# A change to a kernel

A Trainium2 kernel in raw Bass. Each change is traced through the code before it is run; then its result is given, and at the end why.

## The inputs

From the reference program:

~~~python
D_MODEL = 1024
BATCH = 1
SEQ = 512
DEPTH = 1
GRID_W = 64
CTX_LEN = 256
N_MIXERS = 2
N_A_LAYERS = (DEPTH + N_MIXERS - 1) // N_MIXERS
N_B_LAYERS = DEPTH // N_MIXERS
POOL_WINDOWS = (2, 4, 8, 16)
POOL_GROUPS = 4
POOL_GROUP_DIM = D_MODEL // POOL_GROUPS
NA_HEADS = 16
NA_HEAD_DIM = D_MODEL // NA_HEADS
WIN_H = 8
WIN_W = 16
COL_BAND = 2 * WIN_W
D_FF = 2816
CONV_W = 3
ADA_CHUNKS = 6
EPS = 1e-6
NEG_INF = -1e30
DEPTH_2 = 2
N_GDN_LAYERS = (DEPTH_2 + N_MIXERS - 1) // N_MIXERS
N_GLA_LAYERS = DEPTH_2 // N_MIXERS
CHUNK = 64
CONV_K = 4
GDN_HEADS = 8
GDN_DK = 128
GDN_DV = 256
GDN_KEY = GDN_HEADS * GDN_DK
GDN_VAL = GDN_HEADS * GDN_DV
GDN_QKV = 2 * GDN_KEY + GDN_VAL
GDN_IN = GDN_QKV + GDN_VAL + 2 * GDN_HEADS
GLA_HEADS = 4
GLA_DK = 128
GLA_DV = 256
GLA_KEY = GLA_HEADS * GLA_DK
GLA_VAL = GLA_HEADS * GLA_DV
GLA_RANK = 16
GLA_GATE_NORM = 16.0
GLA_IN = 2 * GLA_KEY + 2 * GLA_VAL + GLA_RANK
DEEP_ALPHA = (2.0 * DEPTH_2) ** 0.25
LN_EPS = 1e-5
RMS_EPS = 1e-6
def setup_inputs(seed=0):
    out = dict(first_inputs(seed))
    for name, value in second_inputs(seed + 1).items():
        if name != "x":
            out[name + "_2"] = value
    return out
def setup_inputs(seed=0):
    import zlib
    import numpy as np
    out = dict(_drawn_inputs(seed))
    spreads = {}
    factors = {'mix_pre_g': 3.259,
     'mix_post_g': 3.391,
     'ffn_pre_g': 2.707,
     'ffn_post_g': 3.387,
     'ffn_conv_b': 6.656,
     'gdn_norm_w_2': 8.0,
     'gla_b_gk_2': 6.773,
     'gla_norm_w_2': 8.0}
    for name, (base, spread) in spreads.items():
        noise = np.random.default_rng([zlib.crc32(name.encode()), seed]).standard_normal(out[name].shape)
        drawn = base * np.exp(spread * noise) if base else spread * noise
        out[name] = __import__('jax').numpy.asarray(drawn.astype(out[name].dtype))
    for name, factor in factors.items():
        out[name] = (out[name] * factor).astype(out[name].dtype)
    return out
~~~

## The kernel

This version passes the check below. Parts that the changes do not touch are left out, as marked.

~~~python
import concourse.bass as bass
from concourse import mybir
from concourse.alu_op_type import AluOpType as ALU
from contextlib import ExitStack
P = 128
T, D = 512, 1024
TT, KD = T // P, D // P
DFF = 2816
FC = DFF // P
POOL_GROUPS, POOL_WINDOWS = 4, (2, 4, 8, 16)
GDIM = D // POOL_GROUPS
BAND = P + 16
H, DK, DV = 8, 128, 256
LH = 4
UNIT = 2048
UC = UNIT // KD
LEVELS = 7
EPS, LN_EPS = 1e-6, 1e-5
ALPHA = 4.0 ** 0.25
GATE_NORM = 16.0
KEY_SCALE = DK ** -0.5
UP, DOWN = 2 * DFF // UC, DFF // (UNIT // D * P)
U_UP, U_DOWN = 0, UP
U_GIN = U_DOWN + DOWN
GIN_QK, GIN_V, GIN_GATE = 2 * H * DK // UC, H * DV // UC, H * DV // UC
U_GOUT = U_GIN + GIN_QK + GIN_V + GIN_GATE
GOUT = H * DV // (2 * P)
U_LIN = U_GOUT + GOUT
LIN_QK, LIN_V, LIN_GATE = 2 * LH * DK // UC, LH * DV // UC, LH * DV // UC
U_LOUT = U_LIN + LIN_QK + LIN_V + LIN_GATE
LOUT = LH * DV // (2 * P)
# ... lines 32 to 38 stand in the diff
def band_start(tt):
    return max(P * tt - 8, 0)
def band_cols(tt):
    return min(P * tt + P + 8, T) - band_start(tt)
def build(nc, a, out, debug=None):
    f32, f32r, u32 = mybir.dt.float32, mybir.dt.float32r, mybir.dt.uint32
    ACT = mybir.ActivationFunctionType
    KB = 1024
# ... lines 47 to 55 left out
    PH = XTL0 + 16 * KB
    def at(name, offset, shape, dt=f32):
        return nc.alloc_sbuf_tensor_at(name, [P, *shape], dt, offset=offset)
# ... lines 59 to 63 left out
    ones = at("ones", CONST + 5824, [8])
# ... lines 65 to 67 left out
    stat = at("stat", CONST + 7328, [8, 8])
    glast_exp = at("glast_exp", CONST + 7584, [LH, TT])
    raw = at("raw", RAW0, [2, UNIT])
    wh = at("wh", WH0, [2, UNIT], f32r)
    wl = at("wl", WL0, [2, UNIT], f32r)
    xres = at("xres", XRES0, [TT, D])
    xth = at("xth", XTH0, [KD, T], f32r)
    xtl = at("xtl", XTL0, [KD, T], f32r)
    xn = at("xn", XTH0, [TT, D])
    rows = at("rows", XTL0, [4, P])
    pooled = at("pooled", XTL0, [KD, T])
    pool_scale_row = at("pool_scale_row", PH, [D])
    g1_row = at("g1_row", PH + 4 * KB, [D])
    post1_row = at("post1_row", PH + 8 * KB, [D])
    ada_part = at("ada_part", PH + 12 * KB, [2, 512])
    post2_row = at("post2_row", PH + 16 * KB, [D])
# ... lines 84 to 90 stand in the diff
    cond_cols = at("cond_cols", CONST + 5920, [6, KD])
    mod_cols = at("mod_cols", CONST + 5920 + 192, [4, KD])
    group_rows = at("group_rows", CONST + 5920 + 320, [8])
    SH1, SC1, SH2, SC2, PRE1, PRE2 = range(6)
    conv_out = at("conv_out", PH, [2, 2, T])
    act_parts_h = at("act_parts_h", PH + 24 * KB, [4, T], f32r)
    act_parts_l = at("act_parts_l", PH + 32 * KB, [4, T], f32r)
    acts = at("acts", PH + 48 * KB, [FC, T])
    junk_f = at("junk_f", PH + 8 * KB, [D])
    f_scaled = at("f_scaled", PH + 48 * KB, [TT, D])
# ... lines 101 to 149 left out
    with ExitStack() as ctx:
        ps = ctx.enter_context(nc.psum_tensor("ps", [P, 8, 512], f32))
        made = {}
        def S(name):
            if name not in made:
                made[name] = ctx.enter_context(nc.semaphore(name))
            return made[name]
# ... lines 157 to 159 left out
        w_used = S("w_used")
        ada_full = [S(f"ada_full{s}") for s in range(ADA_SLOTS)]
        def bank2(b):
            return ps[:, b:b + 2, :].rearrange("p b n -> p (b n)")
# ... lines 164 to 167 left out
        def tok(i):
            return slice(i * P, (i + 1) * P)
        def cell(c):
            return c % TT, c // TT
        def cell_bank(m):
            return (4, 5, 7)[m % 3]
        def piece_bank(p):
# ... lines 175 to 180 stand in the diff
            nc.tensor.matmul(o, lh, rh, start=first, stop=False)
            nc.tensor.matmul(o, lh, rl, start=False, stop=False)
            return nc.tensor.matmul(o, ll, rh, start=False, stop=last)
        block = ctx.enter_context(nc.Block())
        @block.sync
        def _(sp):
            def unit(u, src):
                slot, view = src
                sp.dma_start(raw[:, slot, :].rearrange("p (k n) -> p k n", k=view.shape[1]), view)\
# ... lines 190 to 194 left out
            ada_v = cols(a["ada_w"][0], UC)
            w_up = a["ffn_w_up"][0].rearrange("(k p) (c u n) -> c u p k n", p=P, c=2, n=UC)
            w_down = a["ffn_w_down"][0].rearrange("(u k p) n -> u p k n", p=P, k=2)
            w_gin = cols(a["gdn_w_in_2"][0][:, 0:UC * (U_GOUT - U_GIN)], UC)
            w_gout = a["gdn_w_out_2"][0].rearrange("(u k p) n -> u p k n", p=P, k=2)
            w_lin = cols(a["gla_w_in_2"][0][:, 0:UC * (U_LOUT - U_LIN)], UC)
            w_lout = a["gla_w_out_2"][0].rearrange("(u k p) n -> u p k n", p=P, k=2)
            def ada_unit(u):
                if u >= ADA_SLOTS:
                    sp.wait_ge(S("ada_used"), u - ADA_SLOTS + 1)
# ... lines 205 to 210 stand in the diff
            for u in range(4):
# ... lines 212 to 221 stand in the diff
            for u in range(18, 20):
                ada_unit(u)
            unit(1, (1, w_up[1, 0]))
            for u in range(20, ADA):
                ada_unit(u)
            with sp.Fori(1, UP // 2) as i:
                for s in range(2):
                    sp.wait_ge(unit_split, i * 2 + s - 1)
                    unit(None, (s, one(w_up[s], i)))
            def stream(first, n, view):
                with sp.Fori(0, n // 2) as i:
                    for s in range(2):
                        sp.wait_ge(unit_split, first + i * 2 + s - 1)
                        unit(None, ((first + s) % 2, one(view, i * 2 + s)))
                if n % 2:
                    sp.wait_ge(unit_split, first + n - 2)
                    unit(None, ((first + n - 1) % 2, view[n - 1]))
            stream(U_DOWN, DOWN, w_down)
            def gin_unit(n):
                sp.wait_ge(unit_split, U_GIN + n - 1)
# ... lines 242 to 244 left out
            sp.wait_ge(S("neg_done"), 8)
            for b in range(4):
                sp.dma_start(row_order(diag_in[b]), diag_block(neg, b)).then_inc(S("diag_moved"), 16)
            sp.wait_ge(S("diag_moved"), 64)
            sp.dma_start(diag[:].rearrange("p r c -> p (r c)"), diag_in.rearrange("b q r c -> (b q) (r c)")).then_inc(S("diag_read"), 16)
            for n in range(8, 12):
                gin_unit(n)
            sp.wait_ge(S("diag_done"), 2 * 30 + 1)
            sp.dma_start(diag_out.rearrange("b q r c -> (b q) (r c)"), diag[:].rearrange("p r c -> p (r c)")).then_inc(S("diag_moved"), 16)
            sp.wait_ge(S("diag_moved"), 80)
            sp.wait_ge(S("tinv_zero"), 1)
            for b in range(4):
                sp.dma_start(diag_block(tinv, b), row_order(diag_out[b])).then_inc(S("diag_read"), 16)
            for n in range(12, 19):
                gin_unit(n)
            sp.wait_ge(S("u_mm"), H)
            for tt in range(TT):
                sp.dma_start(xres[:, tt, :], x_spill[tt * P:(tt + 1) * P, :]).then_inc(S("x_in"), 16)
# ... lines 263 to 267 left out
            for tt in range(TT):
                sp.wait_ge(S("ln2_done"), tt + 1)
                sp.dma_start(out[0, tt * P:(tt + 1) * P, :], xres[:, tt, :]).then_inc(S("out_written"), 16)
            sp.wait_ge(S("out_written"), 16 * TT)
        @block.gpsimd
        def _(pool):
            nc.gpsimd.memset(ones[:], 1.0).then_inc(S("prepared"), 1)
            nc.gpsimd.memset(group_rows[:], 0.0).then_inc(S("prepared"), 1)
            pool.wait_ge(S("prepared"), 2)
            for c in range(4):
                nc.gpsimd.memset(group_rows[32 * c:32 * c + 1, :], 1.0).then_inc(S("prepared"), 1)
# ... lines 279 to 296 left out
        def _(act):
            def high(u, s, nth):
                act.wait_ge(raw_full[s], (nth + 1) * 16)
                if not (isinstance(u, int) and u < 2):
                    act.wait_ge(w_used, u - 1)
                nc.scalar.activation(wh[:, s, :], raw[:, s, :], ACT.Copy).then_inc(hi_done, 1)
# ... lines 303 to 317 left out
            def parts_high(stage, tt, b):
                act.wait_ge(S("turned"), (stage + 1) * TT + tt + 1)
                nc.scalar.activation(xth[:, :, tt * P:(tt + 1) * P],
                                     bank2(b).rearrange("p (k n) -> p k n", n=P), ACT.Copy).then_inc(S("parts_hi"), 1)
            def layer_norm_sums(first):
                for tt in range(TT + 1):
                    if tt < TT:
                        act.wait_ge(S("ln_sum"), first + tt + 1)
# ... lines 326 to 330 left out
                    if tt < TT:
                        act.wait_ge(S("ln_mean"), first + tt + 1)
# ... lines 333 to 335 left out
            def row(dst, src, name):
                act.dma_start(dst, src.partition_broadcast(P)).then_inc(S(name), 16)
# ... lines 338 to 345 left out
            cb = a["ffn_conv_b"][0].rearrange("(k n) -> k n", n=P)
            nch = 2 * FC
            act.dma_start(rows[0:2 * nch, 1, :], cw[0:2 * nch, :]).then_inc(S("rows_in"), 16)
            act.dma_start(rows[0:nch, 2, :], cw[2 * nch:3 * nch, :]).then_inc(S("rows_in"), 16)
            act.dma_start(rows[nch:2 * nch, 2, :], cb).then_inc(S("rows_in"), 16)
            act.dma_start(rows[:, 3, :], a["gdn_conv_w_2"][0].rearrange("j (k n) -> (j k) n", n=P)).then_inc(S("rows_in"), 16)
# ... lines 352 to 357 stand in the diff
            root(stat[:, 0, 0:TT])
            act.wait_ge(S("inverse_done"), 1)
            for tt in range(TT):
                nc.scalar.activation(xn[:, tt, :], xres[:, tt, :], ACT.Copy, scale=stat[:, 0, tt:tt + 1]).then_inc(S("xn_done"), 1)
            for cb in range(KD):
                act.wait_ge(S("pool_mm"), POOL_GROUPS + cb + 1)
                act.wait_ge(S("cols_done"), 4)
                nc.scalar.activation(pooled[:, cb, :], ps[:, 4 + cb % 4, :], ACT.Copy).then_inc(S("pooled_done"), 1)
            act.wait_ge(S("mods_done"), 2)
            act.wait_ge(S("pooled_done"), KD)
            for cb in range(KD):
                nc.scalar.activation(pooled[:, cb, :], pooled[:, cb, :], ACT.Copy, scale=mod_cols[:, SC1, cb:cb + 1])\
                    .then_inc(S("pooled_done"), 1)
            def norm_square(what, tt):
                act.wait_ge(S("y_mm") if what == "y" else S("x1_done"), tt + 1)
                square_sum(junk[:], bank2(4 + 2 * (tt % 2)) if what == "y" else xres[:, tt, :],
                           stat[:, 1 if what == "y" else 2, tt:tt + 1])
            def norm_root(what, tt):
                root(stat[:, 1 if what == "y" else 2, tt:tt + 1])
                if what == "u":
                    act.wait_ge(S("inverse_done"), 2 + NORM_ORDER.index((what, tt)))
# ... lines 379 to 404 stand in the diff
            with act.Fori(0, UP // 2) as i:
                for s in range(2):
                    high_at(U_UP + 2, i, s)
                    for sub in range(2):
                        chunk = i * 2 + sub + s * FC
                        if sub == 0:
                            act.wait_ge(S("up_half"), i * 2 + s + 1)
                        else:
                            act.wait_ge(w_used, i * 2 + s + 1)
                        act.wait_ge(S("act_done"), i * 2 + sub + 1)
                        act.wait_ge(S("cols_done"), 3)
                        nc.scalar.activation(conv_out[:, s, sub, :], ps[:, 2 * s + sub, :], ACT.Identity,
                                             scale=conv_taps[:, 0, ds(chunk + 2 * FC, 1)],
                                             bias=conv_taps[:, 1, ds(chunk + 2 * FC, 1)]).then_inc(S("conv_mid"), 1)
                    if s == 0:
                        for sub in range(2):
                            act.wait_ge(S("conv_done"), i * 4 + sub + 5)
# ... lines 422 to 439 left out
            for tt in range(TT):
                act.dma_start(x_spill[tt * P:(tt + 1) * P, :], xres[:, tt, :]).then_inc(S("x_spilled"), 16)
# ... lines 442 to 445 left out
            def conv_first(n, sub):
# ... lines 447 to 449 left out
                else:
                    act.wait_ge(w_used, U_GIN + n + 1)
# ... lines 452 to 454 left out
                act.wait_ge(S("cols_done"), 3)
                ch = (8, 0, 16)[min(n // 4, 2)] + 2 * (n % 4 if n < 8 else n - 8) + sub
                nc.scalar.activation(conv_v[:, sub, :], ps[:, piece_bank(piece), :], ACT.Copy,
                                     scale=gdn_taps[:, 3, ch:ch + 1]).then_inc(S("tap3"), 1)
# ... lines 459 to 482 left out
            nc.scalar.activation(ba_cols[0:2 * H, :], ps[0:2 * H, 7, :], ACT.Copy).then_inc(S("ba_exp"), 1)
            conv_first(0, 0)
            act.wait_ge(S("ba_ready"), 1)
            nc.scalar.activation(ba_tmp[:, 0], ba_tmp[:, 0], ACT.Exp, scale=-1.0).then_inc(S("ba_exp"), 1)
# ... lines 487 to 506 left out
            def first(n):
# ... lines 508 to 632 left out
            nc.scalar.activation(gk_low[0:16, :], ps[0:16, 0, :], ACT.Copy).then_inc(S("gk_low_done"), 1)
            def qk_unit(j):
                u = U_LIN + j
                high(u + 2, u % 2, (u + 2) // 2)
                act.wait_ge(w_used, u + 1)
                dst = (qg if j < LIN_QK // 2 else kg)[:, 2 * (j % 2):2 * (j % 2) + 2, :]
                nc.scalar.activation(dst, ps[:, 2 * (j % 2):2 * (j % 2) + 2, :], ACT.Copy,
                                     scale=KEY_SCALE if j < LIN_QK // 2 else 1.0).then_inc(S("lqk_done"), 1)
            qk_unit(0)
            for h in range(LH):
                act.wait_ge(S("gk_mm"), h + 1)
                nc.scalar.activation(zg[:, h, :], ps[:, 4 + h, :], ACT.Identity, bias=bgk_norm[:, h:h + 1]).then_inc(S("gk_z"), 1)
# ... lines 645 to 647 left out
            nc.scalar.activation(eg2[:], eg2[:], ACT.Ln, bias=1.0).then_inc(S("gk_exp"), 1)
# ... lines 649 to 651 left out
            nc.scalar.activation(eg2[:], eg2[:], ACT.Exp, scale=1.0 / GATE_NORM).then_inc(S("kd_exp"), 1)
            nc.scalar.activation(glast_exp[:], bg[:].rearrange("p h (t c) -> p h t c", c=P)[:, :, :, P - 1], ACT.Exp,
                                 scale=1.0 / GATE_NORM).then_inc(S("kd_exp"), 1)
            for j in range(LIN_V + LIN_GATE):
                u = U_LIN + LIN_QK + j
                if j >= 1:
                    act.wait_ge(S("lev_diff"), j)
                    nc.scalar.activation(eg2[:], eg2[:], ACT.Exp, scale=1.0 / GATE_NORM).then_inc(S("lev_exp"), 1)
# ... lines 660 to 665 left out
                act.wait_ge(w_used, u + 1)
                src = bank2(2 * (j % 2)).rearrange("p (t n) -> p t n", n=UC)
                if j < LIN_V:
                    nc.scalar.activation(vg[:, :, j, :], src, ACT.Copy).then_inc(S("lv_done"), 1)
# ... lines 670 to 672 left out
            nc.scalar.activation(eg2[:], bg[:], ACT.Exp, scale=1.0 / GATE_NORM).then_inc(S("qe_exp"), 1)
# ... lines 674 to 684 left out
        def _(v):
            V = nc.vector
            seen = {}
            def own(name):
                seen[name] = seen.get(name, 0) + 1
                v.wait_ge(S(name), seen[name])
            roots = [0]
            def inv_root(x, total, eps, count):
                v.wait_ge(S("squares_summed"), count)
                V.tensor_scalar(x, x, 1.0 / total, eps, ALU.mult, ALU.add).then_inc(S("mean_done"), 1)
                inverse(x)
            def inverse(x):
# ... lines 697 to 699 left out
                own("inverse_done")
            def parts_low(stage, tt, b):
                v.wait_ge(S("parts_hi"), stage * TT + tt + 1)
                cols = slice(tt * P, (tt + 1) * P)
                V.tensor_tensor(xtl[:, :, cols], bank2(b).rearrange("p (k n) -> p k n", n=P),
                                xth[:, :, cols].bitcast(f32), ALU.subtract).then_inc(S("parts_lo"), 1)
            v.wait_ge(S("rows_turned"), 1)
            v.wait_ge(S("c_silu"), 1)
            V.tensor_copy(bgk_norm[:], ps[:, 6, KD:KD + LH + DV // P]).then_inc(S("cols_done"), 1)
            V.tensor_copy(conv_taps[:].rearrange("p a n -> p (a n)"), ps[:, 7, 16:16 + 8 * FC]).then_inc(S("cols_done"), 1)
            V.tensor_copy(gdn_taps[:].rearrange("p a n -> p (a n)"), ps[:, 7, 16 + 8 * FC:16 + 8 * FC + P]).then_inc(S("cols_done"), 1)
# ... lines 711 to 716 stand in the diff
                    V.tensor_copy(band_sum[:, g, :], ps[:, 4 + g, :]).then_inc(S("cols_done"), 1)
            def ada_half(j, half, b):
                v.wait_ge(S("ada_used"), 4 * j + 2 * half + 2)
                if j >= 1:
                    v.wait_ge(S("mod_mm"), j)
                V.tensor_copy(ada_part[:, half, :], ps[:, b + half, :]).then_inc(S("ada_summed"), 1)
            def mod_col(j, b, which, gain=None):
                v.wait_ge(S("mod_mm"), j + 1)
                out, bias = mod_cols[:, which, :], cond_cols[:, which, :]
# ... lines 726 to 744 stand in the diff
                              bank2(4 + 2 * (tt % 2)).rearrange("p (k n) -> p k n", n=P)).then_inc(S("turned_out"), 1)
            inv_root(stat[:, 0, 0:TT], D, EPS, TT)
            band_sums()
# ... lines 748 to 754 stand in the diff
            ada_half(1, 0, 0)
# ... lines 756 to 783 stand in the diff
            turned_out(2)
            turned_out(3)
            ada_half(4, 1, 0)
            mod_col(4, 3, SC2, PRE2)
            v.sem_inc(S("conv_done"), 4)
            v.sem_inc(S("act_done"), 2)
# ... lines 790 to 803 stand in the diff
                        chunk = i * 2 + sub + s * FC
                        src, dst = ps[:, 2 * s + sub, :], conv_out[:, s, sub, :]
                        v.wait_ge(S("conv_mid"), i * 4 + 2 * s + sub + 1)
                        V.scalar_tensor_tensor(dst[:, 1:T], src[:, 0:T - 1], conv_taps[:, 0, ds(chunk, 1)], dst[:, 1:T],
                                               ALU.mult, ALU.add).then_inc(S("conv_left"), 1)
                        v.wait_ge(S("conv_left"), i * 4 + 2 * s + sub + 1)
                        V.scalar_tensor_tensor(dst[:, 0:T - 1], src[:, 1:T], conv_taps[:, 1, ds(chunk, 1)], dst[:, 0:T - 1],
                                               ALU.mult, ALU.add).then_inc(S("conv_done"), 1)
                        if s == 1:
                            v.wait_ge(S("conv_done"), i * 4 + 7 + sub)
# ... lines 814 to 816 left out
            def act_parts(u):
                for kk in range(2):
                    k, slot = u * 2 + kk, (u % 2) * 2 + kk
                    if u >= 2:
                        v.wait_ge(w_used, U_DOWN + u - 1)
# ... lines 822 to 833 left out
            V.tensor_tensor(g2_row[:], bank2(6), post2_row[:], ALU.mult).then_inc(S("mods_done"), 1)
            with v.Fori(4, UP // 2 - 1) as i:
                taps_and_product(i)
            v.wait_ge(S("mods_done"), 6)
# ... lines 838 to 847 left out
            V.tensor_tensor(ba_l[:], ba_raw[:], ba_h[:].bitcast(f32), ALU.subtract).then_inc(S("ba_split"), 1)
            for tt in range(TT):
                inv_root(stat[:, 3, tt:tt + 1], D, EPS, 3 * TT + tt + 1)
                V.scalar_tensor_tensor(f_scaled[:, tt, :], bank2(2 * tt), stat[:, 3, tt:tt + 1], g2_row[:],
                                       ALU.mult, ALU.mult).then_inc(S("scaled"), 1)
                own("scaled")
                V.tensor_tensor(xres[:, tt, :], xres[:, tt, :], f_scaled[:, tt, :], ALU.add).then_inc(S("x2_done"), 1)
# ... lines 855 to 868 left out
            count = [0]
            def step(ins):
                count[0] += 1
                ins.then_inc(S("factors"), 1)
                v.wait_ge(S("factors"), count[0])
# ... lines 874 to 1161 left out
            V.tensor_tensor(low_l[:], low_raw[:], low_h[:].bitcast(f32), ALU.subtract).then_inc(S("low_split"), 1)
# ... lines 1163 to 1169 left out
            V.scalar_tensor_tensor(eg2[:], zg[:], 0.0, eg2[:], ALU.min, ALU.subtract).then_inc(S("gk_log"), 1)
# ... lines 1171 to 1178 left out
            V.tensor_tensor(eg2[:].rearrange("p h (t c) -> p (h t) c", c=P), b_chunk[:, :, P - 1:P].broadcast_to([P, LH * TT, P]),
                            b_chunk, ALU.subtract).then_inc(S("kd_diff"), 1)
# ... lines 1181 to 1194 left out
            for l in range(LEVELS):
# ... lines 1196 to 1203 left out
                V.tensor_tensor(e4[:, :, 1, :], b4[:, :, 1, :], mid, ALU.subtract).then_inc(S("lev_diff"), 1)
# ... lines 1205 to 1217 left out
            for tt in range(TT - 1):
                for h in range(LH):
# ... lines 1220 to 1224 left out
                    else:
                        v.wait_ge(S("st_done"), n - LH + 1)
                        V.scalar_tensor_tensor(states[:, tt, h, :], states[:, tt - 1, h, :], glast_exp[:, h, tt:tt + 1], kv,
                                               ALU.mult, ALU.add).then_inc(S("st_done"), 1)
            for tt in range(TT):
                inv_root(stat[:, 4 + tt, 0:LH], DV, EPS, 6 * TT + TT * H + (tt + 1) * LH)
                v.wait_ge(S("lgate_done"), LIN_GATE)
                for h in range(LH):
                    og = V.scalar_tensor_tensor(gg[:, tt, h, :], ps[:, O_BANK[tt] + h // 2, (h % 2) * DV:(h % 2 + 1) * DV],
                                                stat[:, 4 + tt, h:h + 1], gg[:, tt, h, :], ALU.mult, ALU.mult)
                og.then_inc(S("lo_gated"), 1)
            for tt in range(TT):
                parts_low(2, tt, O_BANK[tt])
            layer_norm(2, "ln2", 6 * TT + TT * H + TT * LH)
        @block.tensor
        def _(pe):
            X = nc.tensor
# ... lines 1242 to 1248 stand in the diff
            turn(ps[:, 7, 16 + 8 * FC:16 + 8 * FC + P], rows[:, 3, :]).then_inc(S("rows_turned"), 1)
            def ada_unit(j, n, b):
                u, o = 4 * j + n, slice((n % 2) * UC, (n % 2 + 1) * UC)
                pe.wait_ge(ada_full[u % ADA_SLOTS], 16 * (u // ADA_SLOTS + 1))
                if n % 2 == 0 and j >= 1:
                    pe.wait_ge(S("ada_summed"), 2 * (j - 1) + n // 2 + 1)
                for k in range(KD):
                    c = 32 * (k % 4)
                    mm = X.matmul(ps[c:c + 32, b + n // 2, o], c_col[:, k:k + 1].broadcast_to([P, 32]), ada[:, u % ADA_SLOTS, k, :],
                                  start=(k < 4), stop=(k >= 4))
                mm.then_inc(S("ada_used"), 1)
            def mod_col(j, b, half):
                pe.wait_ge(S("ada_summed"), 2 * j + half + 1)
                for k in range(4):
                    n = 4 * half + k
                    mm = X.matmul(ps[:, b, n:n + 1], ada_part[:, half, k * P:(k + 1) * P], group_rows[:, 0:1], start=True, stop=True)
                if half:
                    mm.then_inc(S("mod_mm"), 1)
            def mod_row(j, b):
                for half in range(2):
                    pe.wait_ge(S("ada_summed"), 2 * j + half + 1)
                    X.matmul(ps[:, b + half, :], group_rows[:, 0:1].broadcast_to([P, P]), ada_part[:, half, :], start=True, stop=False,
                             skip_group_check=True)
                    for n in range(2):
                        u = 4 * j + 2 * half + n
                        mm = X.matmul(ps[:, b + half, n * UC:(n + 1) * UC], ident[0:ADA, u:u + 1].broadcast_to([ADA, P]),
                                      ada_rows[0:ADA, :], start=False, stop=(n == 1), skip_group_check=True)
                mm.then_inc(S("mod_mm"), 1)
            def pool_block(cb):
                if cb >= 4:
                    pe.wait_ge(S("pooled_done"), cb - 3)
                for tt in range(TT):
                    if cb == 0:
# ... lines 1282 to 1299 stand in the diff
                mm.then_inc(S("turned"), 1)
# ... lines 1301 to 1323 stand in the diff
            ada_unit(0, 3, 0)
            for cb in range(4, KD):
                pool_block(cb)
            mod_col(0, 2, 0)
            mod_col(0, 2, 1)
            for n in range(4):
                ada_unit(1, n, 0)
            mod_col(1, 3, 0)
            mod_col(1, 3, 1)
# ... lines 1333 to 1361 stand in the diff
            def col_chunk(slot, sub, o, split=None):
                whk = wh[:, slot, :].rearrange("p (k n) -> p k n", n=UC)
                wlk = wl[:, slot, :].rearrange("p (k n) -> p k n", n=UC)
                c = slice(sub * P, (sub + 1) * P)
                for k in range(KD):
                    if split:
# ... lines 1368 to 1383 stand in the diff
            for n in range(4):
                ada_unit(5, n, 4)
            with pe.Fori(3, 4) as i:
                up_units(i)
            mod_row(5, 6)
            with pe.Fori(4, UP // 2) as i:
                up_units(i)
            def down_unit(stage, u0, n, lh, ll, ready, banks_read=None, between=None):
                for u in range(n):
                    slot = (u0 + u) % 2
                    whk = wh[:, slot, :].rearrange("p (k n) -> p k n", n=D)
                    wlk = wl[:, slot, :].rearrange("p (k n) -> p k n", n=D)
# ... lines 1396 to 1401 left out
                    if u == 0 and banks_read:
# ... lines 1403 to 1412 left out
                        mm.then_inc(w_used, 1)
                    elif u == 0 and between:
# ... lines 1415 to 1421 left out
                        mm.then_inc(w_used, 1)
                    elif u < n - 1:
# ... lines 1424 to 1428 left out
                        mm.then_inc(w_used, 1)
                    else:
# ... lines 1431 to 1437 left out
                        pe.sem_inc(w_used, 1)
            down_unit(0, U_DOWN, DOWN, lambda k, tt: act_parts_h[:, k % 4, tt * P:(tt + 1) * P],
                      lambda k, tt: act_parts_l[:, k % 4, tt * P:(tt + 1) * P],
                      lambda k: pe.wait_ge(S("act_split"), k + 1), lambda: pe.wait_ge(S("conv_done"), 4 + 2 * FC))
# ... lines 1442 to 1445 left out
            def chunk(n, sub, *between, end=()):
# ... lines 1447 to 1454 left out
                mm.then_inc(S("qkv_half") if sub == 0 else w_used, 1)
# ... lines 1456 to 1663 left out
            def token_unit(slot, b, midway=None):
                whk = wh[:, slot, :].rearrange("p (k n) -> p k n", n=UC)
                wlk = wl[:, slot, :].rearrange("p (k n) -> p k n", n=UC)
# ... lines 1667 to 1705 left out
            for j in range(LIN_QK):
# ... lines 1707 to 1713 left out
                col_chunk(u % 2, 1, ps[:, b + 1, :]).then_inc(w_used, 1)
# ... lines 1715 to 1770 left out
            down_unit(2, U_LOUT, LOUT, lambda k, tt: xth[:, k, tt * P:(tt + 1) * P], lambda k, tt: xtl[:, k, tt * P:(tt + 1) * P],
                      lambda k: None)
def constants():
    import numpy as np
    s, c = np.arange(P)[:, None], np.arange(P)[None, :]
    parts = [s == c, s <= c]
    for l in range(LEVELS):
# ... lines 1778 to 1784 stand in the diff
            lo, hi = max(t - w // 2, 0), min(t + w // 2, T)
# ... lines 1786 to 1792 stand in the diff
          "gdn_w_in_2", "gdn_conv_w_2", "gdn_a_log_2", "gdn_dt_bias_2", "gdn_norm_w_2", "gdn_w_out_2",
          "gla_w_in_2", "gla_w_gk_up_2", "gla_b_gk_2", "gla_norm_w_2", "gla_w_out_2", "ln_g_2", "ln_b_2"]
def kernel(**inputs):
    import numpy as np
    import concourse.bacc as bacc
    from concourse.bass_utils import run_bass_kernel_spmd as run
    nc = bacc.Bacc("TRN2", target_bir_lowering=False, num_devices=1, dynamic_dma_scratch_size=1024)
    arrays = {n: np.ascontiguousarray(inputs[n]) for n in INPUTS}
# ... lines 1801 to 1807 left out
~~~

## The check

Each version is built for the chip and then run in the instruction-level simulator with its race detector on. The run must end, and the outputs must be finite and agree with the reference within bounds. A version can fail by a data race, a semaphore race, a deadlock, NaN or inf, wrong values, a read of memory that it has not written, or a refusal by the build. The simulator fills memory that was never written with NaN and refuses most reads of bytes that still belong to an earlier tile.

## Change 1, to the kernel above

~~~diff
--- before.py
+++ after.py
@@ -32,7 +32,8 @@
 UNITS = U_LOUT + LOUT
 ADA = 6 * D // UC
 ADA_SLOTS = 6
-NORM_ORDER = (("y", 0), ("y", 1), ("u", 0), ("y", 2), ("u", 1), ("y", 3), ("u", 2), ("u", 3))
+NORM_ORDER = tuple((what, tt) for what in "yu" for tt in range(TT))
+BAND_OF = (0, 1, 1, 2)
 NSCAL = 11
 O_BANK = (6, 0, 2, 4)
 GC, BSC, RK, RKI, KEG, KDS, VSC, GL, QA, QS, GLOG = range(NSCAL)
@@ -84,7 +85,11 @@
     g2_row = at("g2_row", PH + 20 * KB, [D])
     band_sum = at("band_sum", PH + 24 * KB, [POOL_GROUPS, T])
     pool_w = at("pool_w", PH + 32 * KB, [POOL_GROUPS, GDIM // P, GDIM])
-    pool_band = at("pool_band", PH + 40 * KB, [POOL_GROUPS, TT, BAND])
+    pool_band = at("pool_band", PH + 40 * KB, [POOL_GROUPS, TT - 1, BAND])
+    scale_rows = at("scale_rows", PH + 16 * KB, [2, D])
+    y_early = at("y_early", PH + 24 * KB, [2, D])
+    y_late = at("y_late", PH + 40 * KB, [2, D])
+    u_ring = at("u_ring", PH + 24 * KB, [4, T])
     ada = at("ada", PH + 50 * KB, [ADA_SLOTS, KD, UC])
     junk = at("junk", PH + 98 * KB, [D])
     ada_rows = at("ada_rows", PH + 103 * KB, [UC])
@@ -175,6 +180,8 @@
             return p % 4 if p < 2 * GIN_QK else p % 3
         def diag_block(x, b):
             return x[32 * b:32 * b + 32].rearrange("p i h t -> p (i h) t")[:, :, 32 * b:32 * b + 32]
+        def y_of(tt):
+            return (y_early if tt < 2 else y_late)[:, tt % 2, :]
         def row_order(q):
             return q.rearrange("q r c -> r q c")
         def mm3(o, lh, ll, rh, rl, first, last):
@@ -205,6 +212,8 @@
                 sp.dma_start(ada[:, u % ADA_SLOTS], ada_v[u]).then_inc(ada_full[u % ADA_SLOTS], 16)
             sp.dma_start(rows[0:KD, 0, :], a["c"][0].rearrange("(k n) -> k n", n=P)).then_inc(S("rows_in"), 16)
             sp.dma_start(ident[:], a["consts"][:, 0:P]).then_inc(S("ident_in"), 16)
+            sp.dma_start(scale_rows[0:1, 0, :], a["pool_scale"][0].rearrange("(a n) -> a n", a=1)).then_inc(S("ident_in"), 16)
+            sp.dma_start(scale_rows[0:1, 1, :], a["mix_post_g"][0].rearrange("(a n) -> a n", a=1)).then_inc(S("ident_in"), 16)
             for tt in range(TT):
                 sp.dma_start(xres[:, tt, :], a["x"][0, tt * P:(tt + 1) * P, :]).then_inc(S("x_in"), 16)
             sp.dma_start(ada_rows[0:ADA, :], a["ada_b"][0].rearrange("(u n) -> u n", n=UC)).then_inc(S("ident_in"), 16)
@@ -212,10 +221,8 @@
                 ada_unit(u)
             sp.dma_start(pool_w[:, 0:2], a["pool_w"][0][0:2].rearrange("g (k p) n -> p g k n", p=P)).then_inc(S("pool_in"), 16)
             sp.dma_start(pool_w[:, 2:4], a["pool_w"][0][2:4].rearrange("g (k p) n -> p g k n", p=P)).then_inc(S("pool_in"), 16)
-            sp.dma_start(pool_scale_row[:], a["pool_scale"][0].partition_broadcast(P)).then_inc(S("pool_in"), 16)
             for u in range(4, 9):
                 ada_unit(u)
-            sp.dma_start(post1_row[:], a["mix_post_g"][0].partition_broadcast(P)).then_inc(S("post_in"), 16)
             for u in range(9, 18):
                 ada_unit(u)
             unit(0, (0, w_up[0, 0]))
@@ -352,6 +359,9 @@
             act.dma_start(pool_band[:].rearrange("p g t n -> p (g t n)"), a["pool_band"]).then_inc(S("band_in"), 16)
             act.wait_ge(S("rows_turned"), 1)
             nc.scalar.activation(c_col[:], ps[:, 6, 0:KD], ACT.Silu).then_inc(S("c_silu"), 1)
+            act.wait_ge(S("rows_turned"), 2)
+            nc.scalar.activation(pool_scale_row[:], bank2(2), ACT.Copy).then_inc(S("c_silu"), 1)
+            nc.scalar.activation(post1_row[:], bank2(0), ACT.Copy).then_inc(S("c_silu"), 1)
             for tt in range(TT):
                 act.wait_ge(S("x_in"), 16 * TT)
                 square_sum(junk[:], xres[:, tt, :], stat[:, 0, tt:tt + 1])
@@ -379,26 +389,19 @@
                     act.wait_ge(S("pool_mm"), POOL_GROUPS + KD)
                     nc.scalar.activation(xn[:, tt, :], xres[:, tt, :], ACT.Copy, scale=stat[:, 2, tt:tt + 1])\
                         .then_inc(S("xn_done"), 1)
-            norm_square("y", 0)
-            norm_root("y", 0)
-            norm_square("y", 1)
-            norm_root("y", 1)
-            norm_square("u", 0)
-            norm_square("y", 2)
-            norm_root("u", 0)
-            norm_root("y", 2)
-            norm_square("u", 1)
-            norm_square("y", 3)
-            norm_root("u", 1)
-            norm_root("y", 3)
-            norm_square("u", 2)
-            norm_root("u", 2)
-            norm_square("u", 3)
-            norm_root("u", 3)
+            for tt in range(TT):
+                norm_square("y", tt)
+                nc.scalar.activation(y_of(tt), bank2(4 + 2 * (tt % 2)), ACT.Copy).then_inc(S("y_copied"), 1)
+                norm_root("y", tt)
+            for tt in range(TT):
+                norm_square("u", tt)
+                norm_root("u", tt)
             high(0, 0, 0)
+            act.wait_ge(S("mods_done"), 5)
+            act.wait_ge(S("turned_out"), TT)
             for k in range(KD):
-                act.wait_ge(S("pooled_ready"), KD + k + 1)
-                nc.scalar.activation(xth[:, k, :], pooled[:, k, :], ACT.Copy).then_inc(S("pooled_done"), 1)
+                nc.scalar.activation(xth[:, k, :], pooled[:, k, :], ACT.Identity, scale=mod_cols[:, SC2, k:k + 1],
+                                     bias=mod_cols[:, SH2, k:k + 1]).then_inc(S("pooled_done"), 1)
             high(1, 1, 0)
             act.wait_ge(S("y_mm"), TT)
             row(post2_row[:], a["ffn_post_g"][0], "alog_in")
@@ -711,6 +714,10 @@
             v.wait_ge(S("rows_turned"), 1)
             V.tensor_copy(cond_cols[:].rearrange("p a k -> p (a k)"), ps[:, 6, 14:62]).then_inc(S("cols_done"), 1)
             v.wait_ge(S("cols_done"), 4)
+            for which, gain in ((SC1, PRE1), (SC2, PRE2)):
+                V.scalar_tensor_tensor(cond_cols[:, which, :], cond_cols[:, which, :], 1.0, cond_cols[:, gain, :], ALU.add, ALU.mult)\
+                    .then_inc(S("cols_done"), 1)
+            v.wait_ge(S("cols_done"), 6)
             def band_sums():
                 for g in range(POOL_GROUPS):
                     v.wait_ge(S("pool_mm"), g + 1)
@@ -726,19 +733,18 @@
                 if gain is None:
                     V.tensor_tensor(out, ps[:, b, 0:KD], bias, ALU.add).then_inc(S("mods_done"), 1)
                 else:
-                    V.scalar_tensor_tensor(out, ps[:, b, 0:KD], 1.0, bias, ALU.add, ALU.add).then_inc(S("cols_done"), 1)
-                    v.wait_ge(S("cols_done"), 10 if which == SC1 else 11)
-                    V.tensor_tensor(out, out, cond_cols[:, gain, :], ALU.mult).then_inc(S("mods_done"), 1)
+                    V.tensor_tensor(ps[:, b, 0:KD], ps[:, b, 0:KD], cond_cols[:, gain, :], ALU.mult).then_inc(S("cols_done"), 1)
+                    v.wait_ge(S("cols_done"), 12 if which == SC1 else 13)
+                    V.tensor_tensor(out, ps[:, b, 0:KD], bias, ALU.add).then_inc(S("mods_done"), 1)
             def norm(what, tt):
                 count = TT + NORM_ORDER.index((what, tt)) + 1
-                if what == "y":
-                    inv_root(stat[:, 1, tt:tt + 1], D, EPS, count)
-                    y = bank2(4 + 2 * (tt % 2))
-                    V.scalar_tensor_tensor(y, y, stat[:, 1, tt:tt + 1], g1_row[:], ALU.mult, ALU.mult).then_inc(S("scaled"), 1)
-                    own("scaled")
-                    V.tensor_tensor(xres[:, tt, :], xres[:, tt, :], y, ALU.add).then_inc(S("x1_done"), 1)
-                else:
-                    inv_root(stat[:, 2, tt:tt + 1], D, EPS, count)
+                inv_root(stat[:, 1 if what == "y" else 2, tt:tt + 1], D, EPS, count)
+            def mixed_in(tt):
+                v.wait_ge(S("y_copied"), tt + 1)
+                y = y_of(tt)
+                V.scalar_tensor_tensor(y, y, stat[:, 1, tt:tt + 1], g1_row[:], ALU.mult, ALU.mult).then_inc(S("scaled"), 1)
+                own("scaled")
+                V.tensor_tensor(xres[:, tt, :], xres[:, tt, :], y, ALU.add).then_inc(S("x1_done"), 1)
             def turned_out(tt):
                 v.wait_ge(S("turned"), tt + 1)
                 V.tensor_copy(pooled[:, :, tt * P:(tt + 1) * P],
@@ -748,7 +754,8 @@
             ada_half(0, 0, 0)
             ada_half(0, 1, 0)
             mod_col(0, 2, SH1)
-            v.wait_ge(S("pool_in"), 48)
+            v.wait_ge(S("pool_in"), 32)
+            v.wait_ge(S("c_silu"), 3)
             V.tensor_tensor(pool_w[:], pool_w[:],
                             pool_scale_row[:].rearrange("p (g n) -> p g n", n=GDIM).unsqueeze(2)
                             .broadcast_to([P, POOL_GROUPS, GDIM // P, GDIM]), ALU.mult).then_inc(S("cols_done"), 1)
@@ -756,28 +763,31 @@
             ada_half(1, 1, 0)
             mod_col(1, 3, SC1, PRE1)
             v.wait_ge(S("mods_done"), 2)
-            v.wait_ge(S("cols_done"), 8)
+            v.wait_ge(S("cols_done"), 10)
             for cb in range(KD):
                 v.wait_ge(S("pooled_done"), KD + cb + 1)
                 V.scalar_tensor_tensor(pooled[:, cb, :], band_sum[:, cb // 2, :], mod_cols[:, SH1, cb:cb + 1], pooled[:, cb, :],
                                        ALU.mult, ALU.add).then_inc(S("pooled_ready"), 1)
             ada_half(2, 0, 0)
+            norm("y", 0)
             ada_half(2, 1, 0)
+            norm("y", 1)
             v.wait_ge(S("mod_mm"), 3)
-            v.wait_ge(S("post_in"), 16)
             V.tensor_tensor(g1_row[:], bank2(2), post1_row[:], ALU.mult).then_inc(S("mods_done"), 1)
             v.wait_ge(S("mods_done"), 3)
-            norm("y", 0)
-            norm("y", 1)
+            mixed_in(0)
+            norm("y", 2)
+            norm("y", 3)
+            mixed_in(1)
+            norm("u", 0)
             ada_half(3, 0, 0)
-            norm("u", 0)
-            norm("y", 2)
+            mixed_in(2)
             norm("u", 1)
             ada_half(3, 1, 0)
-            norm("y", 3)
+            mixed_in(3)
+            mod_col(3, 2, SH2)
             turned_out(0)
             norm("u", 2)
-            mod_col(3, 2, SH2)
             turned_out(1)
             norm("u", 3)
             ada_half(4, 0, 0)
@@ -790,14 +800,11 @@
             v.wait_ge(S("mods_done"), 5)
             v.wait_ge(S("turned_out"), TT)
             for k in range(KD):
-                V.tensor_scalar(pooled[:, k, :], pooled[:, k, :], mod_cols[:, SC2, k:k + 1], mod_cols[:, SH2, k:k + 1],
+                V.tensor_scalar(u_ring[:, k % 4, :], pooled[:, k, :], mod_cols[:, SC2, k:k + 1], mod_cols[:, SH2, k:k + 1],
                                 ALU.mult, ALU.add).then_inc(S("pooled_ready"), 1)
-                if k >= 1:
-                    v.wait_ge(S("pooled_done"), 2 * KD + k)
-                    V.tensor_tensor(xtl[:, k - 1, :], pooled[:, k - 1, :], xth[:, k - 1, :].bitcast(f32), ALU.subtract)\
-                        .then_inc(S("u_lo"), 1)
-            v.wait_ge(S("pooled_done"), 3 * KD)
-            V.tensor_tensor(xtl[:, KD - 1, :], pooled[:, KD - 1, :], xth[:, KD - 1, :].bitcast(f32), ALU.subtract).then_inc(S("u_lo"), 1)
+                v.wait_ge(S("pooled_ready"), KD + k + 1)
+                v.wait_ge(S("pooled_done"), 2 * KD + k + 1)
+                V.tensor_tensor(xtl[:, k, :], u_ring[:, k % 4, :], xth[:, k, :].bitcast(f32), ALU.subtract).then_inc(S("u_lo"), 1)
             def taps_and_product(i):
                 for s in range(2):
                     for sub in range(2):
@@ -1242,7 +1249,7 @@
             def turn(o, x, n=P):
                 return X.transpose(o, x, ident[0:n, 0:n])
             pe.wait_ge(S("rows_in"), 16 * 11)
-            pe.wait_ge(S("ident_in"), 32)
+            pe.wait_ge(S("ident_in"), 64)
             turn(ps[:, 6, 0:62], rows[0:62, 0, :], 62)
             turn(ps[:, 7, 16:16 + 4 * FC], rows[0:4 * FC, 1, :], 4 * FC)
             turn(ps[:, 7, 16 + 4 * FC:16 + 8 * FC], rows[0:4 * FC, 2, :], 4 * FC)
@@ -1282,18 +1289,20 @@
                         pe.wait_ge(S("xn_done"), tt + 1)
                     c0, nc_ = band_start(tt), band_cols(tt)
                     mm = X.matmul(ps[:, 4 + cb % 4, c0:c0 + nc_], xn[:, tt, cb * P:(cb + 1) * P],
-                                  pool_band[:, cb // 2, tt, 0:nc_], start=(tt == 0), stop=(tt == TT - 1), skip_group_check=True)
+                                  pool_band[:, cb // 2, BAND_OF[tt], 0:nc_], start=(tt == 0), stop=(tt == TT - 1), skip_group_check=True)
                 mm.then_inc(S("pool_mm"), 1)
-            def mixed(tt):
-                if tt >= 2:
-                    pe.wait_ge(S("x1_done"), tt - 1)
+            def mixed(t0):
                 for g in range(POOL_GROUPS):
-                    if tt == 0:
+                    if t0 == 0:
                         pe.wait_ge(S("pooled_ready"), 2 * g + 2)
-                    for k in range(2):
-                        mm = X.matmul(ps[:, 4 + 2 * (tt % 2) + g // 2, (g % 2) * GDIM:(g % 2 + 1) * GDIM],
-                                      pooled[:, 2 * g + k, tt * P:(tt + 1) * P], pool_w[:, g, k, :], start=(k == 0), stop=(k == 1))
-                mm.then_inc(S("y_mm"), 1)
+                    for tt in (t0, t0 + 1):
+                        if t0 and g == 0:
+                            pe.wait_ge(S("y_copied"), tt - 1)
+                        for k in range(2):
+                            mm = X.matmul(ps[:, 4 + 2 * (tt % 2) + g // 2, (g % 2) * GDIM:(g % 2 + 1) * GDIM],
+                                          pooled[:, 2 * g + k, tok(tt)], pool_w[:, g, k, :], start=(k == 0), stop=(k == 1))
+                        if g == POOL_GROUPS - 1:
+                            mm.then_inc(S("y_mm"), 1)
             def turn_tile(x, b):
                 for k in range(KD):
                     mm = turn(ps[:, b + k // 4, (k % 4) * P:(k % 4 + 1) * P], x[:, k * P:(k + 1) * P])
@@ -1301,23 +1310,29 @@
             def turn_normed(tt):
                 pe.wait_ge(S("xn_done"), TT + tt + 1)
                 if tt < 2:
-                    pe.wait_ge(S("x1_done"), 3 + tt)
+                    pe.wait_ge(S("y_copied"), 3 + tt)
                 else:
                     pe.wait_ge(S("turned_out"), tt - 1)
                 turn_tile(xn[:, tt, :], 4 + 2 * (tt % 2))
+            pe.wait_ge(S("prepared"), 6)
+            for r in range(2):
+                for half in range(2):
+                    mm = X.matmul(ps[:, 2 - 2 * r + half, :], ones[0:1, 0:1].broadcast_to([1, P]),
+                                  scale_rows[0:1, r, half * 512:(half + 1) * 512], start=True, stop=True)
+            mm.then_inc(S("rows_turned"), 1)
             pe.wait_ge(S("c_silu"), 1)
-            pe.wait_ge(S("prepared"), 6)
             pe.wait_ge(S("cols_done"), 4)
             pe.wait_ge(S("band_in"), 16)
             for g in range(POOL_GROUPS):
                 for tt in range(TT):
                     c0, nc_ = band_start(tt), band_cols(tt)
-                    mm = X.matmul(ps[:, 4 + g, c0:c0 + nc_], ones[:, 0:1].broadcast_to([P, P]), pool_band[:, g, tt, 0:nc_],
+                    mm = X.matmul(ps[:, 4 + g, c0:c0 + nc_], ones[:, 0:1].broadcast_to([P, P]), pool_band[:, g, BAND_OF[tt], 0:nc_],
                                   start=(tt == 0), stop=(tt == TT - 1), skip_group_check=True)
                 mm.then_inc(S("pool_mm"), 1)
+            pe.wait_ge(S("c_silu"), 3)
             ada_unit(0, 0, 0)
             ada_unit(0, 1, 0)
-            pe.wait_ge(S("cols_done"), 8)
+            pe.wait_ge(S("cols_done"), 10)
             for cb in range(4):
                 pool_block(cb)
             ada_unit(0, 2, 0)
@@ -1333,29 +1348,25 @@
             ada_unit(2, 0, 0)
             ada_unit(2, 1, 0)
             pe.wait_ge(S("pooled_done"), KD)
-            pe.wait_ge(S("cols_done"), 9)
+            pe.wait_ge(S("cols_done"), 11)
             mixed(0)
             ada_unit(2, 2, 0)
             ada_unit(2, 3, 0)
             pe.wait_ge(S("mods_done"), 2)
             mod_row(2, 2)
-            mixed(1)
-            ada_unit(3, 0, 0)
-            ada_unit(3, 1, 0)
             mixed(2)
-            ada_unit(3, 2, 0)
-            ada_unit(3, 3, 0)
-            mixed(3)
+            for n in range(4):
+                ada_unit(3, n, 0)
             turn_normed(0)
             pe.wait_ge(S("mods_done"), 3)
             mod_col(3, 2, 0)
             mod_col(3, 2, 1)
+            ada_unit(4, 0, 0)
             turn_normed(1)
-            ada_unit(4, 0, 0)
             ada_unit(4, 1, 0)
             turn_normed(2)
+            ada_unit(4, 2, 0)
             turn_normed(3)
-            ada_unit(4, 2, 0)
             ada_unit(4, 3, 0)
             mod_col(4, 3, 0)
             mod_col(4, 3, 1)
@@ -1368,16 +1379,28 @@
                         split(k)
                     mm = mm3(o, whk[:, k, c], wlk[:, k, c], xth[:, k, :], xtl[:, k, :], k == 0, k == KD - 1)
                 return mm
-            def up_units(i):
+            def first_unit():
+                pe.wait_ge(S("conv_done"), 2)
+                whk, wlk = (w[:, 0, :].rearrange("p (k n) -> p k n", n=UC) for w in (wh, wl))
+                for k in range(KD):
+                    pe.wait_ge(S("u_lo"), k + 1)
+                    for sub in range(2):
+                        c = slice(sub * P, (sub + 1) * P)
+                        mm = mm3(ps[:, sub, :], whk[:, k, c], wlk[:, k, c], xth[:, k, :], xtl[:, k, :], k == 0, k == KD - 1)
+                        if k == KD - 1:
+                            mm.then_inc(S("up_half") if sub == 0 else w_used, 1)
+            def up_units(i, first=False):
                 for s in range(2):
                     pe.wait_ge(unit_split, i * 2 + s + 1)
+                    if first and s == 0:
+                        first_unit()
+                        continue
                     for sub in range(2):
                         pe.wait_ge(S("conv_done"), i * 4 + 2 * s + sub + 1)
-                        split = (lambda k: pe.wait_ge(S("u_lo"), k + 1)) if isinstance(i, int) and s == sub == 0 else None
-                        col_chunk(s, sub, ps[:, 2 * s + sub, :], split).then_inc(S("up_half") if sub == 0 else w_used, 1)
+                        col_chunk(s, sub, ps[:, 2 * s + sub, :]).then_inc(S("up_half") if sub == 0 else w_used, 1)
             pe.wait_ge(S("mods_done"), 5)
             pe.wait_ge(S("ada_summed"), 10)
-            up_units(0)
+            up_units(0, True)
             with pe.Fori(1, 3) as i:
                 up_units(i)
             pe.wait_ge(S("turned_out"), TT)
@@ -1778,7 +1801,7 @@
         n = 1 << l
         parts.append((s // (2 * n) == c // (2 * n)) & (s // n % 2 == 0) & (c // n % 2 == 1))
     consts = np.concatenate(parts, axis=1).astype(np.float32)
-    band = np.zeros((P, POOL_GROUPS, TT, BAND), np.float32)
+    band = np.zeros((P, POOL_GROUPS, TT - 1, BAND), np.float32)
     for g, w in enumerate(POOL_WINDOWS):
         m = np.zeros((T, T), np.float32)
         for t in range(T):
@@ -1786,7 +1809,7 @@
             m[lo:hi, t] = np.float32(1.0) / np.float32(hi - lo)
             m[t, t] -= np.float32(1.0)
         for tt in range(TT):
-            band[:, g, tt, :band_cols(tt)] = m[tt * P:(tt + 1) * P, band_start(tt):band_start(tt) + band_cols(tt)]
+            band[:, g, BAND_OF[tt], :band_cols(tt)] = m[tt * P:(tt + 1) * P, band_start(tt):band_start(tt) + band_cols(tt)]
     return {"consts": consts, "pool_band": band.reshape(P, -1)}
 INPUTS = ["x", "c", "ada_w", "ada_b", "mix_pre_g", "mix_post_g", "ffn_pre_g", "ffn_post_g", "pool_w", "pool_scale",
           "ffn_w_up", "ffn_conv_w", "ffn_conv_b", "ffn_w_down",
~~~

### Trace

1. Hunks in order.
   - Constants: `NORM_ORDER` becomes y0..y3, u0..u3; `BAND_OF=(0,1,1,2)`.
   - Layout from PH: `pool_band` is now 4·3·144·4 = 6912 B at 40K. `scale_rows` takes 16–24K, `y_early` 24–32K, `y_late` 40–48K, `u_ring` 24–32K.
   - SP: two `scale_rows` DMAs on `ident_in`; both broadcast DMAs go.
   - ACT: copies of banks 2,3 and 0,1 on `c_silu`; the y/u loops with `y_copied`; `xth` now comes straight from `pooled`.
   - V: `cond_cols` premultiplied, `cols_done` counts shifted by 2, `mixed_in` split out, norms reordered, `u_ring` loop.
   - PE: scale-row matmuls, paired `mixed`, new `turn_normed` waits, `first_unit`.
   - Host: the band has three blocks.

2. Band sharing. Tile 1 is `m[128:256, 120:264]` and tile 2 is `m[256:384, 248:392]`. The largest window is 16, so every column t in 120..391 has lo = t−w/2 ≥ 0 and hi ≤ 512. Each entry depends only on the row-column difference, and both blocks are shifted by 128. They are equal, so the double host write is harmless. Tiles 0 and 3 keep their own blocks, 136 columns each.

3. Scale rows. SP writes partition 0 only, and PE reads `scale_rows[0:1, r, ...]` only. `ident_in` now gets ident, two rows and `ada_rows`: 4·16 = 64, matching `pe.wait_ge(S("ident_in"), 64)`. The stationary operand `ones[0:1, 0:1].broadcast_to([1, P])` is K=1, M=128, and N is 512, one bank. `ones` is covered by `prepared` 6, which moved ahead of the matmuls. Bank `2 - 2*r + half` gives 2,3 for pool_scale and 0,1 for post_g; ACT copies `bank2(2)` to `pool_scale_row` and `bank2(0)` to `post1_row`. The pairing agrees.

4. Are banks 0–3 released before reuse? PE has `pe.wait_ge(S("c_silu"), 3)` before `ada_unit(0, 0, 0)`. The band sums issued earlier use banks 4–7, so ACT reading 0–3 does not collide. V reads banks 6 and 7 while PE writes 0–3, also disjoint. The later `post2_row` DMA over `scale_rows` is issued by ACT, which already waited `rows_turned` 2.

5. `cols_done` recount: 4 copies, 2 premultiplies = 6, band sums = 10, `pool_w` = 11, SC1 = 12, SC2 = 13. The new or changed waits are V 6, PE 10, V 10, PE 11, and 12/13 inside `mod_col`. All agree. `pool_in` has two DMAs, 32; V also waits `c_silu` 3, which covers both `pool_scale_row` and the later `post1_row` read now that `post_in` is gone.

6. `mod_col` algebra: the old form is (m+1+b)·g; the new is m·g + (b+1)·g. The operand is legal: one PSUM input, one SBUF input, fp32 output into PSUM. The Trainium skill's PSUM page allows VectorE 4-byte writes and at most one PSUM tensor input. Bank 3 is next written by `mod_row(2, 2)`, after `mods_done` 2, and for SC2 by the up projection, after `mods_done` 5. Both follow V's last read.

7. `mixed(0)`: g outermost, tt 0 in banks 4,5 and tt 1 in 6,7. Each `start` clears one bank's bits, yet within a bank the g even group is finished before g odd starts, and finished columns are not accumulated again. `y_mm` goes up at g=3 for each tt. `mixed(2)` waits `y_copied` 1 before bank 4 and 2 before bank 6. ACT squares then copies y in its FIFO, so the copy's completion covers both reads, and V no longer touches these banks.

8. Does `y_early` overwrite live `band_sum`? ACT writes it after `y_mm` 1, whose g=3 matmuls waited `pooled_ready` 8, meaning V finished all eight reads. `y_late` at 40–48K covers `pool_band`; it follows `y_mm` 3, and PE's band matmuls precede that in order. `pool_w` at 32–40K and `ada` at 50K are untouched.

9. Norm counts. ACT squares y0..y3, u0..u3; V's norms go in that same order. u0 waits `inverse_done` 2+4 = 6: one for stat 0, four y, then u0. u3 waits 9. These agree.

10. Deadlock walk. V: `ada_half(2,0)`; norm y0 needs `y_mm` 1, from `mixed(0)`, which needs only earlier V work. `ada_half(2,1)` needs `ada_used` 12, after `mixed(0)`. Norm y1 follows. `mod_mm` 3 needs `ada_summed` 6, just given. `mixed_in(0)` follows; norms y2, y3 need `mixed(2)`, which needs `y_copied` 2, given by ACT after root y0. `mixed_in(1)` and norm u0 need `x1_done` 1.
    `ada_half(3,0)` needs `ada_used` 14, and PE's `ada_unit(3, n)` waits `ada_summed` 5 and 6. `mod_col(3, 2, SH2)` now precedes `turned_out(0)`: does PE need `turned_out` first? PE does `turn_normed(0)` (`xn_done` TT+1, `y_copied` 3), then `mods_done` 3, `ada_summed` 7, 8. All were given. `turn_normed(1)` needs `y_copied` 4. `ada_half(4,0)` needs `ada_used` 18, after `turn_normed(1)`. `turn_normed(2)` needs `turned_out` 1, `turn_normed(3)` needs 2; both come earlier in V. No cycle appears.

11. `turn_normed(0)` writes banks 4,5, last read by ACT's copy of y2 (`y_copied` 3); `turn_normed(1)` writes 6,7 after y3. Covered.

12. The u path. `xth` lies over `xn`, so ACT must not write before PE's last transpose: `act.wait_ge(S("turned_out"), TT)` closes it, with `mods_done` 5 for the scale and bias. `xtl[k]` lies over `pooled[k]`: V waits `pooled_done` 2·8+k+1, so ACT has read it, and `pooled_ready` 8+k+1 covers its own read. For k=0 that is 17 and 9; for k=4, 21 and 13; for k=7, 24 and 16.

13. Two engines now compute u separately. ACT's fma may differ from V's result in the last bit, but `xtl` is V's value minus the actual `xth`, so the parts still sum to V's value. At k=4 `u_ring[0]` is rewritten; the k=0 subtract precedes k=3's scaling, whose completion V awaited. The earlier `y_early` reads there precede `x1_done`, and V's later u norms depend on that through ACT. The later `act_parts_h` use lies behind `u_lo` and the up projection.

14. `first_unit`: banks 0 and 1 accumulate side by side, `start` at k=0 in each. `conv_done` 2 is met by V's `sem_inc` of 4. `up_half` rises on bank 0's last matmul, then `w_used` on bank 1's, as ACT expects. `ada_summed` 10 frees the banks. For s=1 the ordinary branch runs.

15. Weighing. No fault found. The riskiest access is ACT writing `xth` over `xn` without the old per-k `pooled_ready` wait; `act.wait_ge(S("turned_out"), TT)` closes it. The left-out lines of `root`, `square_sum` and the pool queue are not judged. The forecast is a pass.

Verdict before the run: it passes the check (chance of passing: 85 in 100).

### Result

The version passed the check. It also gave the right result on a Trainium2 chip.

## Why change 1 passed

A near version failed with a data race:

~~~text
PsumBankConflict: PSUM bank conflict (core 0): PE WRITE(ps) and the earlier Activation READ(ps) both use PSUM bank 0, partitions 0-31, and nothing orders them: the earlier instruction is Activation instruction #92 and engine PE is only synchronized with Activation instructions through #91.
Prior Instruction I-634 : ACT Activation out=[dt.float32@conv_out_88_set:[[2048, 128], [1, 512]]] in=[dt.float32@ps_set:[[4096, 128], [1, 512]], dt.float32@conv_taps_52_set:R[Activation_tmp_626][[176, 128], [1, 1]], dt.float32@conv_taps_52_set:R[Activation_tmp_632][[176, 128], [1, 1]], 0] func=ActivationFunctionType.Identity  update:S[conv_mid]++1
[cut]
~~~

From that version to this one:

~~~diff
--- before.py
+++ after.py
@@ -1390,8 +1390,8 @@
                         if k == KD - 1:
                             mm.then_inc(S("up_half") if sub == 0 else w_used, 1)
-            def up_units(i):
+            def up_units(i, first=False):
                 for s in range(2):
                     pe.wait_ge(unit_split, i * 2 + s + 1)
-                    if isinstance(i, int) and s == 0:
+                    if first and s == 0:
                         first_unit()
                         continue
@@ -1401,5 +1401,5 @@
             pe.wait_ge(S("mods_done"), 5)
             pe.wait_ge(S("ada_summed"), 10)
-            up_units(0)
+            up_units(0, True)
             with pe.Fori(1, 3) as i:
                 up_units(i)
~~~

In the passing version only `up_units(0, True)` reaches `first_unit`, whose fixed `pe.wait_ge(S("conv_done"), 2)` suits trip 0 alone: V's `v.sem_inc(S("conv_done"), 4)` satisfies it. The calls inside `pe.Fori` keep `first=False` and take `pe.wait_ge(S("conv_done"), i * 4 + 2 * s + sub + 1)`. At i=3, s=sub=0 that asks for 13, which is 4 plus eight for trips 0 and 1 plus the first of trip 2. V gives that increment after waiting on ACT's `conv_mid` for the same bank, so the wait covers ACT's read of bank 0.

The near version chose the branch by `isinstance(i, int) and s == 0`. The message has PE writing bank 0 unordered against an ACT Identity into `conv_out`, so a later trip took `first_unit` and its constant 2. Likely this is the one-trip `pe.Fori(3, 4)`, given a plain integer. The message does not name the trip, and the builder's code is not printed. The older kernel used the same test only to choose `split`; its `conv_done` waits ran on every trip.

The rule comes from the message and the PSUM page: two engines may not use one bank and quadrant unordered.

The trace in hindsight. The forecast was right, with one slip that changes nothing: step 10 says that `mixed_in(1)` needs `x1_done` 1, but its code waits on `y_copied` 2, and only norm u0 needs `x1_done` 1, through ACT's square. Steps 5, 9, 10 and 12 recount correctly: `cols_done` up to 13, `inverse_done` 6 and 9, `ada_summed` 5 to 8, `pooled_done` 17 to 24. Step 14 comes nearest: "`conv_done` 2 is met by V's `sem_inc` of 4" holds for trip 0. It never asks which later calls could enter `first_unit`, though `first=False` answers that. Step 15 ranks the `xth` over `xn` write highest; the near version broke elsewhere. Steps 9 and 10 lean on the left-out bodies of `root` and `square_sum`; the simulator pass settles that doubt for the simulator, and the right result is a separate chip run.

To carry over. When a special first-trip body carries a constant semaphore wait, check that only the first trip can enter it. An explicit flag shows this; the Python type of a loop index may not.
